# A change to a kernel

A Trainium2 kernel in Tile. Each change is traced through the code before it is run; then its result is given, and at the end why.

## The inputs

From the reference program:

~~~python
D_MODEL = 1024
BATCH = 1
SEQ = 2048
DEPTH = 1
N_META = 16
CHUNK = 64
N_PAD = CHUNK - N_META
DN_HEADS = 4
DN_DK = 128
DN_DV = 128
CONV_K = 4
GLA_HEADS = 4
GLA_DK = 64
GLA_DV = 128
GLA_RANK = 16
GLA_NORMALIZER = 16.0
D_FF = 4 * D_MODEL
EPS = 1e-6
DN_QK = DN_HEADS * DN_DK
DN_V = DN_HEADS * DN_DV
GLA_QK = GLA_HEADS * GLA_DK
GLA_V = GLA_HEADS * GLA_DV
MIX_WIDTH = DN_V + GLA_V
SPLITS = (DN_QK, DN_QK, DN_V, DN_V, DN_HEADS, DN_HEADS, GLA_QK, GLA_QK, GLA_V, GLA_V, GLA_RANK)
IN_WIDTH = DN_QK * 2 + DN_V * 2 + DN_HEADS * 2 + GLA_QK * 2 + GLA_V * 2 + GLA_RANK
kernel_name = "hymba_gdn_gla_hybrid"
_drawn_inputs = setup_inputs
def setup_inputs(seed: int = 0) -> dict:
    key = jax.random.key(seed)
    ks = jax.random.split(key, 20)
    f32 = jnp.float32
    x = jax.random.normal(ks[0], (BATCH, SEQ, D_MODEL), f32)
    meta_tokens = jax.random.normal(ks[1], (N_META, D_MODEL), f32)
    norm1_g = 1.0 + 0.02 * jax.random.normal(ks[2], (DEPTH, D_MODEL), f32)
    w_in = jax.random.normal(ks[3], (DEPTH, D_MODEL, IN_WIDTH), f32) * D_MODEL ** -0.5
    conv_w = jax.random.normal(ks[4], (DEPTH, CONV_K, 2 * DN_QK + DN_V), f32) * CONV_K ** -0.5
    a_log = jnp.log(jax.random.uniform(ks[5], (DEPTH, DN_HEADS), f32, 1.0, 16.0))
    dt = jnp.exp(jax.random.uniform(ks[6], (DEPTH, DN_HEADS), f32, math_log(0.001), math_log(0.1)))
    dt_bias = dt + jnp.log(-jnp.expm1(-dt))
    dn_norm_g = 1.0 + 0.02 * jax.random.normal(ks[7], (DEPTH, DN_DV), f32)
    gla_w2 = jax.random.normal(ks[8], (DEPTH, GLA_RANK, GLA_QK), f32) * GLA_RANK ** -0.5
    gla_b = 0.01 * jax.random.normal(ks[9], (DEPTH, GLA_QK), f32)
    gla_norm_g = 1.0 + 0.02 * jax.random.normal(ks[10], (DEPTH, GLA_DV), f32)
    w_out = jax.random.normal(ks[11], (DEPTH, MIX_WIDTH, D_MODEL), f32) * MIX_WIDTH ** -0.5
    norm2_g = 1.0 + 0.02 * jax.random.normal(ks[12], (DEPTH, D_MODEL), f32)
    w_up = jax.random.normal(ks[13], (DEPTH, D_MODEL, D_FF), f32) * D_MODEL ** -0.5
    w_down = jax.random.normal(ks[14], (DEPTH, D_FF, D_MODEL), f32) * D_FF ** -0.5
    final_norm_g = 1.0 + 0.02 * jax.random.normal(ks[15], (D_MODEL,), f32)
    return {"x": x, "meta_tokens": meta_tokens, "norm1_g": norm1_g, "w_in": w_in, "conv_w": conv_w,
            "a_log": a_log, "dt_bias": dt_bias, "dn_norm_g": dn_norm_g, "gla_w2": gla_w2, "gla_b": gla_b,
            "gla_norm_g": gla_norm_g, "w_out": w_out, "norm2_g": norm2_g, "w_up": w_up, "w_down": w_down,
            "final_norm_g": final_norm_g}
def setup_inputs(seed=0):
    import zlib
    import numpy as np
    out = dict(_drawn_inputs(seed))
    spreads = {}
    factors = {'dn_norm_g': 7.003,
     'gla_b': 8.0,
     'gla_norm_g': 6.291,
     'norm2_g': 3.431,
     'final_norm_g': 2.85}
    for name, (base, spread) in spreads.items():
        noise = np.random.default_rng([zlib.crc32(name.encode()), seed]).standard_normal(out[name].shape)
        drawn = base * np.exp(spread * noise) if base else spread * noise
        out[name] = __import__('jax').numpy.asarray(drawn.astype(out[name].dtype))
    for name, factor in factors.items():
        out[name] = (out[name] * factor).astype(out[name].dtype)
    return out
~~~

## The kernel

This version passes the check below. Parts that the changes do not touch are left out, as marked.

~~~python
from contextlib import ExitStack
import numpy as np
import concourse.bass as bass
import concourse.tile as tile
from concourse import mybir
from concourse._compat import with_exitstack
F32 = mybir.dt.float32
F32R = mybir.dt.float32r
I32 = mybir.dt.int32
AF = mybir.ActivationFunctionType
ALU = mybir.AluOpType
PSUM = bass.MemoryType.PSUM
DRAM = bass.MemoryType.DRAM
D = 1024
SEQ = 2048
NMETA = 16
EPS = 1e-6
TB = 512
NB = SEQ // TB
# ... lines 20 to 34 left out
def hybrid_kernel(ctx: ExitStack, tc: tile.TileContext, I: dict, out: bass.AP):
    nc = tc.nc
    V, A, G, T = nc.vector, nc.scalar, nc.gpsimd, nc.tensor
    cp = ctx.enter_context(tc.tile_pool(name="const", bufs=1))
    dp = ctx.enter_context(tc.tile_pool(name="scratch", bufs=1, space=DRAM))
    mmp = ctx.enter_context(tc.tile_pool(name="mmp", bufs=4, space=PSUM))
    wp = ctx.enter_context(tc.tile_pool(name="wts", bufs=2))
    wstack = ctx.enter_context(ExitStack())
    wk = wstack.enter_context(tc.tile_pool(name="work", bufs=2))
    def const(name, shape, src=None, dt=F32):
        t = cp.tile(shape, dt, name=name)
        if src is not None:
# ... lines 47 to 51 left out
    def mm(name):
        return mmp.tile([128, 512], F32, name=name, tag="mm")
# ... lines 54 to 65 left out
    def rsqrt(pool, name, ss, p, n, scale, eps, r=None):
        u = pool.tile([128, n], F32, name=f"{name}_u", tag=f"rsu{n}")
        V.tensor_scalar(out=u[:p], in0=ss, scalar1=scale, scalar2=eps, op0=ALU.mult, op1=ALU.add)
        if r is None:
# ... lines 70 to 74 left out
    def wchunk(src, n, q=wp, eng=V):
# ... lines 76 to 79 left out
        with tc.high_priority(offset=HP):
            A.copy(out=hi[:, :, 0:n], in_=raw[:, :, 0:n])
# ... lines 82 to 85 left out
    def split(src, hi, lo, scale=None):
        if scale is None:
            A.copy(out=hi, in_=src)
            V.tensor_tensor(out=lo, in0=src, in1=hi.bitcast(F32), op=ALU.subtract)
        else:
            A.activation(out=hi, in_=src, func=AF.Copy, scale=scale)
            V.scalar_tensor_tensor(out=lo, in0=src, scalar=scale, in1=hi.bitcast(F32), op0=ALU.mult, op1=ALU.subtract)
# ... lines 93 to 97 left out
    qkv_d = [dp.tile([128, 12, TB], F32, name=f"qkv_d{b}") for b in range(NB)]
    gv_d = [dp.tile([4, 128, 512], F32, name=f"gv_d{b}") for b in range(NB)]
    gate_d = [dp.tile([4, 128, 1024], F32, name=f"gate_d{b}") for b in range(NB)]
    gla_d = [dp.tile([128, 6, TB], F32, name=f"gla_d{b}") for b in range(NB)]
    gcr_d = [dp.tile([16, 128], F32, name=f"gcr_d{b}") for b in range(NB)]
    gcm_d = dp.tile([4, NMETA], F32, name="gcm_d")
    mix_d = [dp.tile([128, 8, TB], F32, name=f"mix_d{b}") for b in range(NB)]
    xs_d = [dp.tile([128, NK, TB], F32, name=f"xs_d{b}") for b in range(NB)]
    rb_d = [dp.tile([128, TB], F32, name=f"rb_d{b}") for b in range(NB)]
# ... lines 107 to 110 left out
    def ps(name):
        return bps.tile([128, 512], F32, name=name, tag="ps")
# ... lines 113 to 115 left out
    beta = [bp.tile([128, 4, 4], F32, name=f"beta{b}") for b in range(NB)]
    gct = [bp.tile([128, 4, 4], F32, name=f"gct{b}") for b in range(NB)]
# ... lines 118 to 125 left out
    def phase_a(b, kc, late=None):
# ... lines 127 to 144 left out
        rb = wk.tile([128, 512], F32, name="rb", tag="rb", bufs=1)
# ... lines 146 to 153 left out
        def stats():
            if late is not None:
# ... lines 156 to 163 left out
            pb = mm("rstd_bc")
# ... lines 165 to 168 left out
            A.copy(out=rb, in_=pb)
            if meta:
# ... lines 171 to 177 left out
                for half in range(2):
                    c0 = 64 * half
                    V.tensor_tensor(
                        out=eq[:, half, :], in0=ident[:, c0 : c0 + NMETA], in1=ident[:, c0 + 32 : c0 + 32 + NMETA], op=ALU.add
# ... lines 182 to 184 left out
        def step(between):
            for job in list(stages):
                if between or not job[1]:
                    job[1] = next(job[0], None)
                    if job[1] is None:
                        stages.remove(job)
        def group(src, n, chan, evac, on_done, meta_n=0, on_meta=None, mid=None):
            banks = [mm("pa") for _ in range(4)]
            pm = ps("pmeta") if meta_n else None
            mh = meta_n // 2
            for kk in range(4):
# ... lines 196 to 207 left out
                for q in range(4 if meta_n else 0):
                    half, k2 = divmod(q, 2)
                    T.matmul(
                        pm[32 * q : 32 * q + 32, 0:mh],
                        lhsT=hm[:, 2 * kk + k2, :],
                        rhs=raw[:, k2, half * mh : (half + 1) * mh],
# ... lines 214 to 216 left out
            if mid is not None:
                mid()
            if meta_n:
                sb = k4("msb")
                V.tensor_copy(out=sb[:, 0:mh], in_=pm[:, 0:mh])
                po = ps("pmeta2")
# ... lines 223 to 228 left out
                else:
                    for half in range(2):
                        T.matmul(po[0:NMETA, half * mh : (half + 1) * mh], lhsT=eq[:, half, :], rhs=sb[:, 0:mh], start=True, stop=True)
# ... lines 232 to 236 left out
        def scalars(sm, p, nt, bt, gc, gcr):
# ... lines 238 to 241 left out
            A.activation(out=th[:p], in_=sm[:p, :, 0:4], func=AF.Tanh, scale=0.5)
# ... lines 243 to 252 left out
            pg = mm("pgc")
# ... lines 254 to 257 left out
            pr = mm("pgr")
# ... lines 259 to 262 left out
        def gla_decay(sm, p, nt, dst, done=None):
            n = nt * p
            yield True
            pt = mm("pglr")
# ... lines 267 to 269 left out
            A.copy(out=glrT[:, 0:n], in_=pt[0:16, 0:n])
            for j in range(2):
                yield True
                px = mm("pgla")
# ... lines 274 to 278 left out
                A.activation(out=e[:, 0:n], in_=e[:, 0:n], func=AF.Exp, scale=-1.0)
# ... lines 280 to 282 left out
            if done is not None:
                done()
        sm = wk.tile([128, 4, 24], F32, name="sm", tag="sm", bufs=1)
        def evac_tok(t, pt):
            st = av("tok")
            A.activation(out=st[:, 0:NTOK], in_=pt[:, 0:NTOK], func=AF.Copy, scale=rt[:, t : t + 1])
            return st
        def gate_piece(y, t, c0, n):
            th = t512("gth")
            A.activation(out=th[:, 0:n], in_=y, func=AF.Tanh, scale=0.5)
# ... lines 293 to 297 left out
        def decays():
# ... lines 299 to 303 left out
            if meta:
                jobs.append(scalars(smm, NMETA, 1, beta_m, gct_m, gcm_d))
                jobs.append(gla_decay(smm, NMETA, 1, [gla_m[:, 2, :], gla_m[:, 3, :]]))
# ... lines 307 to 315 left out
        def evac_g(j, pt):
            st = av("gqk")
            V.scalar_tensor_tensor(out=st[:, 0:TB], in0=pt, scalar=0.125 if j < 2 else 1.0, in1=rb, op0=ALU.mult, op1=ALU.mult)
# ... lines 319 to 323 left out
        def conv_group(i):
            def meta_c(pm):
# ... lines 326 to 341 left out
                A.activation(out=z, in_=y, func=AF.Tanh, scale=0.5)
# ... lines 343 to 345 left out
            def evac_c(j, pt):
                raw = av("craw")
                V.tensor_tensor(out=raw[:, 3 : TB + 3], in0=pt, in1=rb, op=ALU.mult)
                return raw
            def done_c(j, raw):
# ... lines 351 to 354 left out
                A.activation(out=y, in_=raw[:, 0:TB], func=AF.Copy, scale=convw[:, m, 0:1])
# ... lines 356 to 360 left out
                A.activation(out=th, in_=y, func=AF.Tanh, scale=0.5)
# ... lines 362 to 369 left out
        if late is not None:
# ... lines 371 to 374 left out
        if late is not None:
# ... lines 376 to 381 left out
    def b2k(name, tag, bufs, dt=F32):
# ... lines 383 to 388 left out
    def load_gcb(gcb, c):
        if c is not None:
# ... lines 391 to 394 left out
    def dn_pre(c):
        p = C if c is not None else NMETA
        r = {}
        gcb = b2k("gcb", "gcb", 2)
        if c is not None:
# ... lines 400 to 408 left out
        pk = ps("pk")
# ... lines 410 to 416 left out
        if c is not None:
            n8 = 8
            pq = ps("pq")
# ... lines 420 to 426 left out
        V.tensor_scalar(out=nkh[:p], in0=ss[:p, 0:4], scalar1=0.5, scalar2=2 * EPS, op0=ALU.mult, op1=ALU.add)
        V.tensor_tensor(out=nkh[:p], in0=nkh[:p], in1=rk[:p, 0:4], op=ALU.mult)
        brk2 = bp.tile([128, 4], F32, name="brk2", tag="brk2", bufs=5)
        V.tensor_tensor(out=brk2[:p], in0=rk[:p, 0:4], in1=rk[:p, 0:4], op=ALU.mult)
        V.tensor_tensor(out=brk2[:p], in0=brk2[:p], in1=bt[:p], op=ALU.mult)
        nbrk2 = bp.tile([128, 4], F32, name="nbrk2", tag="nbrk2", bufs=2)
        V.tensor_scalar(out=nbrk2[:p], in0=brk2[:p], scalar1=-1.0, scalar2=None, op0=ALU.mult)
        if c is not None:
# ... lines 435 to 438 left out
        V.tensor_scalar(out=ngc[:p], in0=gc[:p], scalar1=-1.0, scalar2=None, op0=ALU.mult)
        egd = bp.tile([128, 4], F32, name="egd", tag="egd", bufs=2)
        V.tensor_tensor(out=egd[:p], in0=gcb[:p, :, p - 1], in1=ngc[:p], op=ALU.add)
        A.activation(out=egd[:p], in_=egd[:p], func=AF.Exp)
        kdt = b2k("kdt", "kdt", 4)
        V.tensor_tensor(out=kdt[:p], in0=h4(pk)[:p], in1=bc4(egd[:p], 128, p), op=ALU.mult)
# ... lines 445 to 450 left out
        pkk = ps("pkk")
# ... lines 452 to 458 left out
        if c is not None:
            pqk = ps("pqk")
# ... lines 461 to 467 left out
    def dn_inverse(rs):
        meta = rs[0]["c"] is None
        nq = 1 if meta else 4
        w = NMETA if meta else 32
        L = 4 * nq * len(rs)
        name = "m" if meta else str(rs[0]["c"])
        d1 = dp.tile([L, w, w], F32, name=f"inv_u{name}")
        d2 = dp.tile([L, w, w], F32, name=f"inv_v{name}")
        for i, r in enumerate(rs):
# ... lines 477 to 497 left out
        for i, r in enumerate(rs):
# ... lines 499 to 502 left out
    def dn_levels(rs):
        for r in rs:
            U = vt = r["U"]
            wt = b2k("wt", "tmp", 6)
            V.transpose(out=wt.rearrange("p a b -> p (a b)"), in_=vt.rearrange("p a b -> p (a b)"))
            G.memset(wt[0:32, :, 32:64], 0.0)
            rt = b2k("rt", "tmp", 6)
            pr = ps("pr5")
            for h in range(4):
                for q in (0, 2):
                    a, z = slice(32 * q, 32 * q + 32), slice(32 * q + 32, 32 * q + 64)
                    T.matmul(h4(pr)[z, h, a], lhsT=U[a, h, z], rhs=wt[a, h, a], start=True, stop=True)
            for q in (0, 2):
                a, z = slice(32 * q, 32 * q + 32), slice(32 * q + 32, 32 * q + 64)
                A.copy(out=rt[z, :, a], in_=h4(pr)[z, :, a])
            pp = ps("pp5")
            for h in range(4):
                for q in (0, 2):
                    a, z = slice(32 * q, 32 * q + 32), slice(32 * q + 32, 32 * q + 64)
                    T.matmul(h4(pp)[a, h, z], lhsT=rt[z, h, a], rhs=vt[z, h, z], start=True, stop=True)
                a, z = slice(0, 32), slice(32, 64)
                T.matmul(h4(pp)[z, h, a], lhsT=vt[z, h, z], rhs=rt[z, h, a], start=True, stop=True)
            a, z = slice(0, 32), slice(32, 64)
            V.tensor_copy(out=wt[z, :, a], in_=h4(pp)[z, :, a])
            for q in (0, 2):
                a, z = slice(32 * q, 32 * q + 32), slice(32 * q + 32, 32 * q + 64)
                V.tensor_copy(out=vt[a, :, z], in_=h4(pp)[a, :, z])
            pr = ps("pr6")
            a, z = slice(0, 64), slice(64, 128)
            for h in range(4):
                T.matmul(h4(pr)[z, h, a], lhsT=U[a, h, z], rhs=wt[a, h, a], start=True, stop=True)
            A.copy(out=rt[z, :, a], in_=h4(pr)[z, :, a])
            pp = ps("pp6")
            for h in range(4):
                T.matmul(h4(pp)[a, h, z], lhsT=rt[z, h, a], rhs=vt[z, h, z], start=True, stop=True)
            V.tensor_copy(out=vt[a, :, z], in_=h4(pp)[a, :, z])
    def post(po, scale, gate, mix):
# ... lines 540 to 543 left out
        if scale is not None:
            V.tensor_tensor(out=ms, in0=ms, in1=scale, op=ALU.mult)
            V.tensor_tensor(out=ms, in0=ms, in1=scale, op=ALU.mult)
        f = rsqrt(bp, "f", ms, 128, 4, 1.0 / 128, EPS)
        if scale is not None:
            V.tensor_tensor(out=f, in0=f, in1=scale, op=ALU.mult)
# ... lines 550 to 553 left out
    def dn_rec(r, gate, mix, first):
# ... lines 555 to 557 left out
        if c is not None:
# ... lines 559 to 563 left out
        pv = ps("pv")
# ... lines 565 to 567 left out
        V.tensor_tensor(out=rr[:p], in0=h4(pv)[:p], in1=bc4(r["nkh"][:p], 128, p), op=ALU.mult)
        egc = b2k("egc", "tmp", 6)
        A.activation(out=egc[:, :, 0:p], in_=gcb[:, :, 0:p], func=AF.Exp)
        if c is not None:
# ... lines 572 to 575 left out
            pk = ps("pks")
# ... lines 577 to 579 left out
        py = ps("py")
# ... lines 581 to 583 left out
        V.tensor_tensor(out=vs[:p], in0=h4(py)[:p], in1=bc4(brk2[:p], 128, p), op=ALU.mult)
        if c is not None:
            po = ps("po")
# ... lines 587 to 589 left out
        pu = ps("pu")
# ... lines 591 to 599 left out
        if c is not None:
            post(po, r["rq"], gate, mix)
    NRM = 1.0 / 16.0
    def gla_meta():
# ... lines 604 to 606 left out
        V.tensor_tensor(out=kd[:, :, 0:n], in0=bv[:, :, n - 1 : n].broadcast_to([128, 2, n]), in1=bv, op=ALU.subtract)
        A.activation(out=kd[:, :, 0:n], in_=kd[:, :, 0:n], func=AF.Exp, scale=NRM)
        V.tensor_tensor(out=kd[:, :, 0:n], in0=kd[:, :, 0:n], in1=gla_m[:, 0:2, :], op=ALU.mult)
        pt = ps("pkd")
# ... lines 611 to 613 left out
        A.copy(out=kdt[:n], in_=pt[:n, 0:256].rearrange("p (a b) -> p a b", a=2))
        pu = ps("pgu")
# ... lines 616 to 627 left out
    def gla(c, gate, mix):
# ... lines 629 to 640 left out
        V.tensor_tensor(out=c64(dq), in0=b4, in1=b4[:, :, :, 32:33].broadcast_to([128, 2, 2, 64]), op=ALU.subtract)
        qi = bp.tile([128, 2, 128], F32, name="qi", tag="qi", bufs=1)
        ki = bp.tile([128, 2, 128], F32, name="ki", tag="ki", bufs=1)
        A.activation(out=qi, in_=dq, func=AF.Exp, scale=NRM)
        A.activation(out=ki, in_=dq, func=AF.Exp, scale=-NRM)
        V.tensor_tensor(out=qi, in0=qi, in1=gl[:, 0:2, :], op=ALU.mult)
        V.tensor_tensor(out=ki, in0=ki, in1=gl[:, 2:4, :], op=ALU.mult)
        eb = t1k("eb")
        A.activation(out=eb, in_=bv, func=AF.Exp, scale=NRM)
        dl = t1k("dl")
        V.tensor_tensor(out=c64(dl), in0=b4[:, :, :, 63:64].broadcast_to([128, 2, 2, 64]), in1=b4, op=ALU.subtract)
        A.activation(out=dl, in_=dl, func=AF.Exp, scale=NRM)
# ... lines 653 to 658 left out
        V.tensor_tensor(out=ga, in0=eb[:, :, 63], in1=eb[:, :, 127], op=ALU.mult)
# ... lines 660 to 662 left out
        at = ATs[0]
        pa = [ps(f"pA{i}")[:, 0:256].rearrange("p (j c) -> p j c", j=2) for i in range(2)]
# ... lines 665 to 680 left out
                data=o[64:128, :, 64:128],
            )
        pt = ps("pkd")
        for j in range(2):
            T.transpose(pt[:, j * 128 : (j + 1) * 128], kd[:, j, 64:192], ident)
        kdt = bp.tile([128, 2, 128], F32, name="gkdt", tag="gkdt", bufs=1)
        A.copy(out=kdt, in_=pt[:, 0:256].rearrange("p (a b) -> p a b", a=2))
        po = ps("pog")
        for h in range(4):
            j, rr = h // 2, slice(64 * (h % 2), 64 * (h % 2) + 64)
            T.matmul(h4(po)[:, h, :], lhsT=at[:, 2 * (h % 2) + h // 2, :], rhs=gv[:, h * 128 : (h + 1) * 128], start=True, stop=False)
            T.matmul(h4(po)[:, h, :], lhsT=qg[:, j, 0:128], rhs=Sg[:, h, :], start=False, stop=True)
        pu = ps("pgu")
        for h in range(4):
            j, r0 = h // 2, 64 * (h % 2)
            T.matmul(
                pu[r0 : r0 + 64, j * 128 : (j + 1) * 128],
                lhsT=kdt[:, j, r0 : r0 + 64],
                rhs=gv[:, h * 128 : (h + 1) * 128],
                start=True,
                stop=True,
            )
        for h in range(4):
            j, rr = h // 2, slice(64 * (h % 2), 64 * (h % 2) + 64)
            V.scalar_tensor_tensor(
                out=Sg[rr, h, :],
                in0=Sg[rr, h, :],
                scalar=ga[rr, j : j + 1],
                in1=pu[rr, j * 128 : (j + 1) * 128],
                op0=ALU.mult,
                op1=ALU.add,
            )
        post(po, None, gate, mix)
    def scan_meta():
        r = dn_pre(None)
        dn_inverse([r])
        dn_rec(r, None, None, True)
        gla_meta()
    late_mix = []
    def flush_mix(keep=0):
        while len(late_mix) > keep:
            c, i, mix = late_mix.pop(0)
            b, t = divmod(c, 4)
            pm = ps("pmix")
            for h in range(4):
                T.transpose(h4(pm)[:, h, :], mix[:, h, :], ident)
# ... lines 727 to 736 stand in the diff
                gate = b2k("gate", "gate", 2)
# ... lines 738 to 751 stand in the diff
        u = rsp("n3_u")
        for x in terms:
            for t in range(nt):
                o = pf[0][:, t : t + 1] if len(terms) == 1 else pf[t][:, 0:1]
                T.matmul(o, lhsT=x[:, t * 128 : (t + 1) * 128], rhs=ones[:, 0:1], start=x is terms[0], stop=x is terms[-1])
        f = rsp("n3_r")
        w = nt // len(pf)
        for t, p in enumerate(pf):
            V.tensor_scalar(
                out=u[:, t * w : (t + 1) * w], in0=p[:, 0:w], scalar1=1.0 / D, scalar2=EPS, op0=ALU.mult, op1=ALU.add
            )
        G.tensor_tensor(out=f[:, 0:nt], in0=u[:, 0:nt], in1=mhalf[:, 0:nt], op=ALU.pow)
        pb = bank("pfb")
        for t in range(nt):
            dg = dgt("dg")
            if t % 2:
                V.tensor_scalar(out=dg, in0=ident, scalar1=f[:, t : t + 1], scalar2=None, op0=ALU.mult)
            else:
                A.activation(out=dg, in_=ident, func=AF.Copy, scale=f[:, t : t + 1])
            T.matmul(pb[:, t * 128 : (t + 1) * 128], lhsT=ones, rhs=dg, start=True, stop=True)
        return pb[:, 0:n]
    def square_sum(tot, x, first, tmp, eng=G):
        if first:
            A.activation(out=tot, in_=x, func=AF.Square)
            return
        sq = tmp("sqk")[:, 0 : x.shape[-1]]
        A.activation(out=sq, in_=x, func=AF.Square)
        eng.tensor_tensor(out=tot, in0=tot, in1=sq, op=ALU.add)
    def tail_part(kc):
        g2, fg, gain = kc
        ev = ctx.enter_context(tc.tile_pool(name="ev", bufs=1, reuse_waits="tile"))
        def e512(name, tag, bufs, dt=F32):
            return ev.tile([128, TB], dt, name=name, tag=tag, bufs=bufs)
        small = [
            lambda name: ev.tile([128, 128], F32, name=name, tag="dge", bufs=1),
            lambda name: ev.tile([128, 4], F32, name=name, tag=name, bufs=2),
        ]
        sqt = lambda name: e512(name, "sq", 2)
        def raws():
            s = ctx.enter_context(ExitStack())
            pool = s.enter_context(tc.tile_pool(name="raw", bufs=1, reuse_waits="tile"))
# ... lines 793 to 799 stand in the diff
                nc.sync.dma_start(out=m, in_=mix_d[b][:, k, :])
# ... lines 801 to 807 stand in the diff
                    _, wh, wl = wchunk(I["wo"][half, c], 512)
                    for j in range(4):
# ... lines 810 to 836 stand in the diff
        def bank2(name):
            return mm2p.tile([128, 512], F32, name=name, tag="mm")
        def bank(name):
            turn[0] ^= 1
            return bank2(name) if turn[0] else mm(name)
        opa = ctx.enter_context(tc.tile_pool(name="opa", bufs=1, side="right", reuse_waits="tile"))
        def wpair(hi, lo, x):
            with tc.high_priority(offset=HP):
                A.copy(out=hi, in_=x)
                V.tensor_tensor(out=lo, in0=x, in1=hi.bitcast(F32), op=ALU.subtract)
        def wtile():
            return [wp.tile([128, 2, 512], F32R, name=f"w7{x}", tag=f"w{x}") for x in "hl"]
        def halves(hi, lo):
            return [(hi[:, i], lo[:, i]) for i in range(2)]
        y_d = [dp.tile([128, NK, TB], F32, name=f"y_d{i}") for i in range(2)]
        def kept(name):
            return e512(name, "x", 16)
        def layer1(raw_s, x7, later):
            b11, b12, b22, b21 = x7
            s = ctx.enter_context(ExitStack())
            opb = s.enter_context(tc.tile_pool(name="opb", bufs=1, side="right", reuse_waits="tile"))
            ops = {}
            s7t = [opb.tile([128, 2, 512], F32, name="s7", tag="s7", bufs=2)]
            def operand(name, pool, tag, src):
                o = [[pool.tile([128, TB], F32R, name=f"{name}{x}", tag=f"{tag}{x}", bufs=n) for _ in range(4)] for x, n in tag_bufs(tag)]
                ops[name] = list(zip(*o))
                for (hi, lo), x in zip(ops[name], src):
                    split(x, hi, lo)
            def tag_bufs(tag):
                return [(x, 8 if tag == "o" else 4) for x in "hl"]
            def comb(o, a, b, op=ALU.subtract):
                for x, y, z in zip(o, a, b):
                    V.tensor_tensor(out=x, in0=y, in1=z, op=op)
            def t1s():
                return [opb.tile([128, TB], F32, name="t1", tag="t1", bufs=4) for _ in range(4)]
            def four(tiles):
                return [x[:, i] for x in tiles for i in range(2)]
            operand("B11", opa, "o", b11)
            operand("B21", opa, "o", b21)
            t1 = t1s()
            comb(t1, b12, b11)
            operand("B22", opb, "B22", b22)
            t3 = four([s7t.pop(0), opb.tile([128, 2, 512], F32, name="s7", tag="s7", bufs=2)])
            comb(t3, b22, b12)
            comb(b11, t3, b11, ALU.add)
            operand("T2", opb, "T2", b11)
            operand("T1", opb, "T1", t1)
            t4 = t1s()
            comb(t4, b21, b11)
            raw_s.close()
# ... lines 887 to 890 left out
            for g in range(16):
# ... lines 892 to 899 left out
                with tc.high_priority(offset=HP):
                    V.tensor_tensor(out=s12[:, 0], in0=rc[:, 0], in1=rc[:, 1], op=ALU.add)
                    V.tensor_tensor(out=s12[:, 1], in0=s12[:, 0], in1=ra[:, 0], op=ALU.subtract)
                hi, lo = wtile()
                wpair(hi, lo, s12)
                w["S1"], w["S2"] = halves(hi, lo)
                with tc.high_priority(offset=HP):
                    V.tensor_tensor(out=s34[:, 0], in0=ra[:, 0], in1=rc[:, 0], op=ALU.subtract)
                    V.tensor_tensor(out=s34[:, 1], in0=ra[:, 1], in1=s12[:, 1], op=ALU.subtract)
                hi, lo = wtile()
                wpair(hi, lo, s34)
                w["S3"], w["S4"] = halves(hi, lo)
                hi, lo = [e512("w22", f"w{x}", 1, F32R) for x in "hl"]
                wpair(hi, lo, rc[:, 1])
                w["A22"] = (hi, lo)
                def prod(a, b):
                    o = bank("p7")
                    for k in range(4):
                        js = slice(k * 128, (k + 1) * 128)
                        mm3(o, [x[:, js] for x in w[a]], ops[b][k], k == 0, k == 3)
                    return o
                r1, u, r5, u2 = [e512("r", "r", 4) for _ in range(4)]
                q11, q21, q12, q22 = [kept(f"q{i}") for i in (11, 21, 12, 22)]
                p = prod("A11", "B11")
                A.copy(out=r1, in_=p)
                p = prod("A12", "B21")
                V.tensor_tensor(out=q11, in0=p, in1=r1, op=ALU.add)
                p = prod("S2", "T2")
                V.tensor_tensor(out=u, in0=p, in1=r1, op=ALU.add)
                p = prod("S1", "T1")
                A.copy(out=r5, in_=p)
                G.tensor_tensor(out=q12, in0=u, in1=r5, op=ALU.add)
                p = prod("S3", "T3")
                V.tensor_tensor(out=u2, in0=p, in1=u, op=ALU.add)
                G.tensor_tensor(out=q22, in0=u2, in1=r5, op=ALU.add)
                p = prod("S4", "B22")
                V.tensor_tensor(out=q12, in0=p, in1=q12, op=ALU.add)
                p = prod("A22", "T4")
                V.tensor_tensor(out=q21, in0=p, in1=u2, op=ALU.add)
                for x in (q11, q22, q12, q21):
                    A.activation(out=x, in_=x, func=AF.Relu)
                for x in (q11, q22, q12, q21):
                    A.activation(out=x, in_=x, func=AF.Square)
                c1, c3, c2 = kept("c1"), kept("c3"), kept("c2")
                for i, x in ((0, q11), (2, q22)):
                    nc.sync.dma_start(out=sq_d[i][:, g, :], in_=x)
                nc.sync.dma_start(out=sq_d[1][:, g, :], in_=q21)
                V.tensor_tensor(out=c1, in0=q12, in1=q11, op=ALU.subtract)
                V.tensor_tensor(out=c3, in0=q22, in1=q12, op=ALU.subtract)
                V.tensor_tensor(out=c2, in0=c3, in1=q11, op=ALU.add)
# ... lines 950 to 957 stand in the diff
            dn_s = ctx.enter_context(ExitStack())
            dn = dn_s.enter_context(tc.tile_pool(name="dn", bufs=1, side="right", reuse_waits="tile"))
            E, S4 = [], {}
            def d512(name, bufs=1):
                return dn.tile([128, 512], F32, name=name, tag=name, bufs=bufs)
            tots = [d512("tot7", 2) for _ in range(2)]
            fb0 = [d512("fb7", 2) for _ in range(2)]
            s10 = [d512("s1", 2) for _ in range(2)]
            br0 = [dn.tile([128, 2, 512], F32, name="br", tag="br", bufs=4) for _ in range(4)]
            def moving(srcs, g, cols=slice(0, TB)):
                m = len(srcs)
                n = cols.stop - cols.start
                br = br0.pop(0) if br0 else dn.tile([128, 2, 512], F32, name="br", tag="br", bufs=4)
                for i, q in enumerate(srcs):
                    nc.sync.dma_start(out=br[:, i, 0:n], in_=sq_d[q][:, g, cols])
                hi, lo = [dn.tile([128, 2, 512], F32R, name=f"b{x}", tag=f"b{x}", bufs=2) for x in "hl"]
                wpair(hi[:, 0:m, 0:n], lo[:, 0:m, 0:n], br[:, 0:m, 0:n])
                return [(hi[:, i, 0:n], lo[:, i, 0:n]) for i in range(m)]
            def step(banks, ws, bs, g):
                for o, (ah, al), b in zip(banks, ws, bs):
                    for m in range(4):
                        js = slice(m * 128, (m + 1) * 128)
                        mm3(o[m], (ah[:, js], al[:, js]), b, g == 0, g == 15)
            def wraw(g, sel):
                r = wp.tile([128, 2, 512], F32, name="w7", tag="wr", bufs=3)
                nc.sync.dma_start(out=r, in_=I["dn7"][g][:, sel, :])
                return r
            def banks8():
                return [[mm("p7") for _ in range(4)], [bank2("p7") for _ in range(4)]]
            def yt(name):
                return [kept(name) for _ in range(4)]
            def residual(o, blk, m0):
                for m in range(4):
                    t = e512("xr", "r", 4)
                    nc.sync.dma_start(out=t, in_=xs_d[b0 + blk][:, m0 + m, :])
                    V.tensor_tensor(out=o[m], in0=o[m], in1=t, op=ALU.add)
            def split_s4(g):
                hi = dn.tile([128, 512], F32R, name="s4h", tag="s4h", bufs=16)
                A.copy(out=hi, in_=E[g])
                if g in (1, 9):
                    lo = dn.tile([128, 512], F32R, name="s4l", tag="s4l", bufs=2)
                else:
                    lo = opa.tile([128, 512], F32R, name="s4l", tag="oh" if g < 8 else "ol", bufs=8)
                V.tensor_tensor(out=lo, in0=E[g], in1=hi.bitcast(F32), op=ALU.subtract)
                S4[g] = (hi, lo)
            bk = banks8()
            for g in range(16):
# ... lines 1005 to 1007 left out
                step(bk, halves(hi, lo), moving((0, 1), g), g)
                V.tensor_tensor(out=r[:, 0], in0=r[:, 0], in1=r[:, 1], op=ALU.add)
                E.append(opa.tile([128, 512], F32, name="ek", tag="oh" if g < 8 else "ol", bufs=8))
                A.copy(out=E[g], in_=r[:, 0])
            r1, c11 = yt("r1"), yt("c11")
            for m in range(4):
                with tc.high_priority(offset=HP):
                    A.copy(out=r1[m], in_=bk[0][m])
                    V.tensor_tensor(out=c11[m], in0=bk[1][m], in1=r1[m], op=ALU.add)
            residual(c11, 0, 0)
            bk = banks8()
            for g in range(16):
                r = wraw(g, slice(2, 4))
                t = s10.pop(0) if s10 else d512("s1", 2)
                with tc.high_priority(offset=HP):
# ... lines 1023 to 1026 left out
                step(bk, halves(hi, lo), moving((3, 6), g), g)
# ... lines 1028 to 1031 left out
            for m in range(4):
                with tc.high_priority(offset=HP):
                    A.copy(out=r5[m], in_=bk[0][m])
                    V.tensor_copy(out=c21[m], in_=bk[1][m])
            residual(c21, 0, 4)
            bk = banks8()
            for g in range(16):
# ... lines 1039 to 1042 left out
                with tc.high_priority(offset=HP):
                    V.tensor_tensor(out=t[:, 1], in0=a11, in1=r[:, 0], op=ALU.subtract)
                    V.tensor_tensor(out=t[:, 0], in0=r[:, 1], in1=t[:, 1], op=ALU.subtract)
                hi, lo = wtile()
                wpair(hi, lo, t)
                step(bk, halves(hi, lo), moving((5, 4), g), g)
                if last and g % 2 == 0:
                    split_s4(g)
            for m in range(4):
                with tc.high_priority(offset=HP):
                    V.tensor_tensor(out=r1[m], in0=r1[m], in1=bk[0][m], op=ALU.add)
                    u3 = e512("u3", "r", 4)
                    V.tensor_tensor(out=u3, in0=r1[m], in1=bk[1][m], op=ALU.add)
                V.tensor_tensor(out=c21[m], in0=c21[m], in1=u3, op=ALU.add)
                V.tensor_tensor(out=r1[m], in0=r1[m], in1=r5[m], op=ALU.add)
                V.tensor_tensor(out=r5[m], in0=r5[m], in1=u3, op=ALU.add)
            c12, c22 = r1, r5
            residual(c12, 1, 0)
            residual(c22, 1, 4)
            def scaled(blk, top, low, cs, fb):
                fs = (fb0.pop(0) if fb0 else d512("fb7", 2))[:, 0 : cs.stop - cs.start]
                A.copy(out=fs, in_=fb)
                for k in range(NK):
                    x = (top if k < 4 else low)[k % 4][:, cs]
                    V.scalar_tensor_tensor(out=x, in0=x, scalar=fg[:, k : k + 1], in1=fs, op0=ALU.mult, op1=ALU.mult)
                    c0 = (b0 + blk) * TB
                    nc.sync.dma_start(out=out[128 * k : 128 * (k + 1), c0 + cs.start : c0 + cs.stop], in_=x)
            if not last:
                nxt = raws()
                load_raws(nxt[1], b0 + 2)
                for k in range(NK):
                    square_sum(tots[0], (c11 + c21)[k], k == 0, sqt)
                    nc.sync.dma_start(out=y_d[0][:, k, :], in_=(c11 + c21)[k])
                for m in range(4):
                    square_sum(tots[1], c22[m], m == 0, sqt)
                    nc.sync.dma_start(out=y_d[1][:, 4 + m, :], in_=c22[m])
                bk = [mm("p7") for _ in range(4)]
                for g in range(16):
                    hi, lo = [x[:, 0] for x in wtile()]
                    wpair(hi, lo, E[g])
                    step([bk], [(hi, lo)], moving((2,), g), g)
                for m in range(4):
                    with tc.high_priority(offset=HP):
                        V.tensor_tensor(out=c12[m], in0=c12[m], in1=bk[m], op=ALU.add)
                    square_sum(tots[1], c12[m], False, sqt)
                    nc.sync.dma_start(out=y_d[1][:, m, :], in_=c12[m])
                for i in range(2):
                    fb = e512("fbl", "tot", 1)
# ... lines 1091 to 1097 stand in the diff
                            x = kept("y")
                            nc.sync.dma_start(out=x, in_=y_d[i][:, k, :])
                            V.scalar_tensor_tensor(out=x, in0=x, scalar=fg[:, k : k + 1], in1=fb, op0=ALU.mult, op1=ALU.mult)
                            nc.sync.dma_start(out=out[128 * k : 128 * (k + 1), (b0 + i) * TB : (b0 + i + 1) * TB], in_=x)
                    return go
                dn_s.close()
                return nxt, [later(i) for i in range(2)]
            def final2():
                for k in range(NK):
                    square_sum(tots[0], (c11 + c21)[k], k == 0, sqt)
                fb = token_scale([tots[0]], bank2, *small)
                scaled(0, c11, c21, slice(0, TB), fb)
            def final3(h):
                cs = slice(256 * h, 256 * h + 256)
                t = tots[1][:, cs]
                more = [t]
                for m in range(4):
                    x = c12[m][:, cs]
                    if h and m == 3:
                        sq = sqt("sq")[:, 0:256]
                        A.activation(out=sq, in_=x, func=AF.Square)
                        more.append(sq)
                    else:
                        square_sum(t, x, False, sqt, V if h else G)
                fb = token_scale(more, bank2, *small, 256)
                scaled(1, c12, c22, cs, fb)
            for k in range(4):
                square_sum(tots[1], c22[k], k == 0, sqt)
            for h in range(2):
                cs = slice(256 * h, 256 * h + 256)
                bk = [mm("p7") for _ in range(4)]
                for g in range(16):
                    b = moving((2,), g, cs)[0]
                    for m in range(4):
                        js = slice(m * 128, (m + 1) * 128)
                        mm3(bk[m][:, 0:256], [x[:, js] for x in S4[g]], b, g == 0, g == 15)
                    if h == 0 and g == 2:
                        final2()
                    if h and g == 2:
                        final3(0)
                for m in range(4):
                    with tc.high_priority(offset=HP):
                        V.tensor_tensor(out=c12[m][:, cs], in0=c12[m][:, cs], in1=bk[m][:, 0:256], op=ALU.add)
            final3(1)
        def load_raws(x7, b0):
            b11, b12, b22, b21 = x7
            for b, x in ((b0, b11 + b21), (b0 + 1, b12 + b22)):
                rb = e512("rb", "wh" if b % 2 else "wl", 1)
                nc.sync.dma_start(out=rb, in_=rb_d[b])
# ... lines 1147 to 1153 stand in the diff
    def small(name, shape, src=None):
        t = wk.tile(shape, F32, name=name, bufs=1)
        if src is not None:
            nc.sync.dma_start(out=t, in_=src)
        return t
    g1 = small("g1", [128, NK], I["g1"])
    ealog = small("ealog", [128, 4])
    dtb = small("dtb", [128, 4])
    w2 = small("w2", [16, 256])
    gb = small("gb", [128, 2])
    convw = small("convw", [128, 12, 4])
    tails = small("tails", [128, 12, 3])
    rmask = small("rmask", [128, 512])
    g2 = const("g2", [128, NK])
    gain = const("gain", [128, 2])
    fg = const("fg", [128, NK])
    def late_consts(part):
        if part == 0:
            nc.sync.dma_start(out=ident, in_=I["ident"])
        elif part == 1:
            for t, k in ((tri, "tri"), (convw, "convw"), (w2, "w2"), (gb, "gb")):
                nc.sync.dma_start(out=t, in_=I[k])
            for t, k in ((ealog, "alog"), (dtb, "dtb"), (rmask, "rmask")):
                nc.sync.dma_start(out=t, in_=I[k].broadcast_to(list(t.shape)))
            A.activation(out=ealog, in_=ealog, func=AF.Exp)
        else:
            for t, k in ((madd, "madd"), (mint, "mint"), (g2, "g2"), (gain, "gain"), (fg, "fg")):
                nc.sync.dma_start(out=t, in_=I[k])
            V.tensor_scalar(out=gain, in0=gain, scalar1=0.5, scalar2=None, op0=ALU.mult)
    ka = (convw, tails, g1, ealog, dtb, w2, gb, rmask)
# ... lines 1184 to 1195 stand in the diff
    x = np.asarray(i["x"])[0]
    w_in = np.asarray(i["w_in"])[0]
    def tiles(w, groups):
        n = w.shape[1] // groups
        return c(w.reshape(-1, 2, 128, n, groups).transpose(3, 0, 2, 1, 4))
    dq, dk, dv, dz, sm, gq, gk, gv, gr, glr = np.split(w_in, np.cumsum([512, 512, 512, 512, 8, 256, 256, 512, 512]), axis=1)
    conv = np.asarray(i["conv_w"])[0].T.reshape(3, 4, 128, 4)[[1, 0, 2]].reshape(12, 128, 4).transpose(1, 0, 2)
    s, t = np.arange(128)[:, None], np.arange(128)[None, :]
    a = {
        "x": x,
        "xT": x.reshape(NB, TB, NK, 128).transpose(0, 2, 3, 1),
        "meta": np.asarray(i["meta_tokens"]),
        "metaT": np.asarray(i["meta_tokens"]).reshape(NMETA, NK, 128).transpose(2, 1, 0),
        "wch": tiles(np.concatenate([dk, dq, dv, gq, gk], axis=1), 512),
        "wtk": tiles(np.concatenate([sm, glr, gv, dz, gr], axis=1), NTOK),
        "wo": tiles(np.asarray(i["w_out"])[0], 512),
        "up7": np.asarray(i["w_up"])[0].reshape(2, 4, 128, 16, 2, 128).transpose(3, 2, 4, 0, 1, 5).reshape(16, 128, 4, 512),
        "dn7": np.asarray(i["w_down"])[0].reshape(16, 2, 128, 2, 512).transpose(0, 2, 3, 1, 4).reshape(16, 128, 4, 512),
        "convw": conv,
        "g1": np.asarray(i["norm1_g"])[0].reshape(NK, 128).T,
        "g2": np.asarray(i["norm2_g"])[0].reshape(NK, 128).T,
        "fg": np.asarray(i["final_norm_g"]).reshape(NK, 128).T,
        "gain": np.stack([np.asarray(i["dn_norm_g"])[0], np.asarray(i["gla_norm_g"])[0]], axis=1),
        "w2": np.asarray(i["gla_w2"])[0],
        "gb": np.asarray(i["gla_b"])[0].reshape(2, 128).T,
        "alog": np.asarray(i["a_log"]),
        "dtb": np.asarray(i["dt_bias"]),
        "ident": np.eye(128, dtype=np.float32),
        "tri": (s <= t).astype(np.float32),
        "madd": np.where(s <= t, 0.0, NEG).astype(np.float32),
        "mint": (s <= t).astype(np.int32),
        "rmask": (np.arange(512) % 64 != 0).astype(np.float32)[None],
    }
    return {k: c(v) for k, v in a.items()}
def build(arrays):
    import concourse.bacc as bacc
    nc = bacc.Bacc("TRN2", target_bir_lowering=False, num_devices=1)
    ins = {
        k: nc.dram_tensor(f"in_{k}_dram", v.shape, mybir.dt.from_np(v.dtype), kind="ExternalInput").ap()
        for k, v in arrays.items()
    }
    out = nc.dram_tensor("out_0_dram", (D, SEQ), F32, kind="ExternalOutput").ap()
    with tile.TileContext(nc, schedule_with_timeline_sim=True) as tc:
        hybrid_kernel(tc, ins, out)
    return nc
def kernel(**inputs):
    from concourse.bass_utils import run_bass_kernel_spmd
# ... lines 1243 to 1246 left out
~~~

## The check

Each version is built for the chip and then run in the instruction-level simulator with its race detector on. The run must end, and the outputs must be finite and agree with the reference within bounds. A version can fail by a data race, a semaphore race, a deadlock, NaN or inf, wrong values, a read of memory that it has not written, or a refusal by the build. The simulator fills memory that was never written with NaN and refuses most reads of bytes that still belong to an earlier tile. Tile gives a tile its slot at its first write; tiles of one tag take their slots in the order in which the code first writes them, while other ready work may be reordered; a deadlock over slots is found when the kernel is built.

## Change 1, to the kernel above

~~~diff
--- before.py
+++ after.py
@@ -727,10 +727,10 @@
             mt = b2k("mixt", "tmp", 6)
             A.copy(out=mt, in_=h4(pm))
             nc.sync.dma_start(out=mix_d[b][:, 4 * i : 4 * i + 4, t * 128 : (t + 1) * 128], in_=mt)
-    def scan_block(b):
-        rs = [dn_pre(4 * b + t) for t in range(4)]
-        flush_mix()
+    def scan_block(b, rs):
         dn_inverse(rs)
+        nxt = []
+        dn_levels(rs[0:1])
         for t, r in enumerate(rs):
             c = r["c"]
             for i in (1, 0):
@@ -738,14 +738,17 @@
                 nc.sync.dma_start(out=gate.rearrange("p h c -> p (h c)"), in_=gate_d[b][t][:, i * 512 : (i + 1) * 512])
                 mix = b2k("mix", "mix", 2)
                 if i == 0:
-                    dn_levels([r])
+                    dn_levels(rs[t + 1 : t + 2])
                     dn_rec(r, gate, mix, False)
                 else:
                     gla(c, gate, mix)
                 flush_mix()
                 late_mix.append((c, i, mix))
-        if b == NB - 1:
+            if b + 1 < NB:
+                nxt.append(dn_pre(c + 4))
+        if b + 1 == NB:
             flush_mix()
+        return nxt
     def token_scale(terms, bank, dgt, rsp, n=512):
         nt = n // 128
         pf = [bank("pf") for _ in range(nt if len(terms) > 1 else 1)]
@@ -793,7 +796,7 @@
             return s, [[pool.tile([128, TB], F32, name=n, tag=n, bufs=4) for _ in range(4)] for n in ("b11", "b12", "b22", "b21")]
         raw_s, x7 = raws()
         b11, b12, b22, b21 = x7
-        def wo_block(b, x):
+        def wo_block(b, x, between=None):
             mx = []
             for k in range(NK):
                 m = e512("mixk", "wh" if k % 2 else "wl", 1)
@@ -801,7 +804,7 @@
                 o = [e512(f"mx{y}", "x", 16, F32R) for y in "hl"]
                 split(m, *o, gain[:, k // 4 : k // 4 + 1])
                 mx.append(o)
-            tot = e512("tot", "tot", 1)
+            tot = None
             for half in range(2):
                 banks = [mm("pc") for _ in range(4)]
                 for c in range(4):
@@ -810,27 +813,33 @@
                         js = slice(j * 128, (j + 1) * 128)
                         for k2 in range(2):
                             mm3(banks[j], (wh[:, k2, js], wl[:, k2, js]), mx[2 * c + k2], c == 0 and k2 == 0, c == 3 and k2 == 1)
+                if half == 0:
+                    if between is not None:
+                        between(ps)
+                    tot = e512("tot", "tot", 1)
                 for j in range(4):
                     k = 4 * half + j
                     t = x[k] if x else e512("x", "r", 4)
                     nc.sync.dma_start(out=t, in_=I["xT"][b, k])
                     V.tensor_tensor(out=t, in0=t, in1=banks[j], op=ALU.add)
                     nc.sync.dma_start(out=xs_d[b][:, k, :], in_=t)
-                    square_sum(tot, t, k == 0, sqt)
-            rb = token_scale([tot], mm, *small)
-            if x:
-                norm(x, rb)
-            else:
-                t = e512("x", "r", 4)
-                A.copy(out=t, in_=rb)
-                nc.sync.dma_start(out=rb_d[b], in_=t)
+                    square_sum(tot, t, k == 0, sqt, V)
+            def scale(bk):
+                rb = token_scale([tot], bk, *small)
+                if x:
+                    norm(x, rb)
+                else:
+                    t = e512("x", "r", 4)
+                    A.copy(out=t, in_=rb)
+                    nc.sync.dma_start(out=rb_d[b], in_=t)
+            return scale
         def norm(x, rb):
             for k in range(NK):
                 V.scalar_tensor_tensor(out=x[k], in0=x[k], scalar=g2[:, k : k + 1], in1=rb, op0=ALU.mult, op1=ALU.mult)
-        wo_block(0, b11 + b21)
-        wo_block(1, b12 + b22)
-        wo_block(2, None)
-        wo_block(3, None)
+        sc = wo_block(0, b11 + b21)
+        sc = wo_block(1, b12 + b22, sc)
+        sc2 = wo_block(2, None, sc)
+        sc3 = wo_block(3, None, sc2)
         scan.close()
         mm2p = ctx.enter_context(tc.tile_pool(name="mm2", bufs=4, space=PSUM))
         turn = [0]
@@ -950,8 +959,8 @@
                 V.tensor_tensor(out=q21, in0=q21, in1=c2, op=ALU.subtract)
                 for i, x in ((3, c1), (4, c3), (5, c2), (6, q21)):
                     nc.sync.dma_start(out=sq_d[i][:, g, :], in_=x)
-                if later and g in (0, 1):
-                    later[g]()
+                if later and g < len(later):
+                    later[g](bank)
             opc_s.close()
             s.close()
         def layer2(b0, last):
@@ -1091,7 +1100,7 @@
                     A.copy(out=fb, in_=token_scale([tots[i]], bank2, *small))
                     nc.sync.dma_start(out=rb_d[b0 + i], in_=fb)
                 def later(i):
-                    def go():
+                    def go(bk):
                         fb = e512("fbl", "tot", 1)
                         nc.sync.dma_start(out=fb, in_=rb_d[b0 + i])
                         for k in range(NK):
@@ -1147,7 +1156,7 @@
                 for k in range(NK):
                     nc.sync.dma_start(out=x[k], in_=xs_d[b][:, k, :])
                 norm(x, rb)
-        layer1(raw_s, x7, None)
+        layer1(raw_s, x7, [sc3])
         (raw_s, x7), later = layer2(0, False)
         layer1(raw_s, x7, later)
         layer2(2, True)
@@ -1184,12 +1193,14 @@
     kc = (g2, fg, gain)
     phase_a(0, ka, late_consts)
     scan_meta()
+    rs = [dn_pre(t) for t in range(4)]
     for b in range(NB):
-        if b + 1 == NB:
-            wstack.close()
-        scan_block(b)
         if b + 1 < NB:
             phase_a(b + 1, ka)
+        else:
+            wstack.close()
+        with tc.high_priority(offset=2500):
+            rs = scan_block(b, rs)
     tail_part(kc)
 def _layout(i):
     c = np.ascontiguousarray
~~~

### Trace

**Step 1. The hunks.**
- 727: `scan_block` takes `rs` as an argument. The four `dn_pre` calls and the opening `flush_mix()` go, and `dn_levels(rs[0:1])` follows `dn_inverse`. Touches tags `tmp`, `ps`.
- 738: `dn_levels` runs one chunk ahead. `dn_pre(c + 4)` is traced after chunk `c`. Touches tags `gcb` (2), `kdt` (4), `brk2` (5), `nbrk2` (2), `egd` (2), `ps`, and the tiles `qkv_d`, `gcr_d`, `beta`, `gct` of block b+1.
- 793, 801: `wo_block` gains `between`; `tot` is created later. Tag `tot` has 1 slot.
- 810: `between(ps)` runs after half 0's matmuls, `square_sum` adds on V, and the scale step becomes a closure `scale(bk)`. Tags `tot`, `r` (4), `ps`, `mm`.
- 950, 1091: `later[g](bank)` and `go(bk)`.
- 1147: `sc3` is handed to the first `layer1`.
- 1184: `dn_pre(0..3)` before the loop, `phase_a(b + 1)` before `scan_block(b)`, and the scan at high priority.

**Step 2. Who writes block b+1's data before `dn_pre(c + 4)` reads it?**
At b=0 the order is `phase_a(1)`, then `scan_block(0)` with `dn_pre(4..7)`, all in block 1. At b=1 it is `phase_a(2)`, then `dn_pre(8..11)`. At b=2 it is `phase_a(3)`, then `dn_pre(12..15)`. At b=3 `wstack.close()` runs and `if b + 1 < NB` blocks any further `dn_pre`. `dn_pre(0..3)` follows `phase_a(0, ...)`. `qkv_d`, `gcr_d`, `beta` and `gct` are one tile per block, so running ahead overwrites nothing.

**Step 3. The removed `flush_mix()`.**
At most one entry is pending in `late_mix`. Mix (3,0) is now flushed after `gla(4)`, inside the loop of the next block. Live `mix` tiles are then (3,0) and (4,1), which is two tiles for two slots. Mix (4,0) takes the slot of (3,0), whose transposes are already traced. `if b + 1 == NB: flush_mix()` empties the list before `tail_part` reads `mix_d`.

**Step 4. Tag `gcb`, two slots: lifetimes.**
`dn_pre` has `gcb = b2k("gcb", "gcb", 2)` and reads it in `in0=gcb[:p, :, p - 1]`. `dn_rec` reads a `gcb` in `A.activation(out=egc..., in_=gcb..., func=AF.Exp)`. The passing code made four `dn_pre` calls before any `dn_rec` with two slots, so `gcb` cannot live from `dn_pre` to `dn_rec` for c not None. The helper `load_gcb(gcb, c)` fits a reload; the lines of `dn_rec` that decide it (555 to 563) are left out. With short-lived tiles in both places, the new order rec(0), pre(4), rec(1), pre(5) puts each tile's readers ahead of the write two allocations later.

**Step 5. Tags that live from `dn_pre` to `dn_rec`.**
- `kdt`, four slots: kdt0..3 are written before the loop. kdt4 needs the slot of kdt0, whose reader lies in `dn_rec(0)`. `nxt.append(dn_pre(c + 4))` stands after the `for i in (1, 0)` loop, so it follows `dn_rec(0)`. Middle trip: kdt9 follows rec(5). Last: kdt15 follows rec(11). There are never more than four live.
- `brk2`, five slots: four live plus one.
- `nbrk2` and `egd` have two slots and survived four consecutive `dn_pre` calls, so they die inside `dn_pre`.
- The allocations of `U`, `nkh`, `rq` and the q/k tiles are left out. Four of `U`, `nkh` and `rq` were live at once in the passing code, since `dn_inverse(rs)` came after all four `dn_pre`, so each of these has at least four slots. The new count at `dn_pre(c+4)` is chunks c+1..c+4, again four.

**Step 6. Does `dn_levels` run once per chunk, before its `dn_rec`?**
It updates `vt = r["U"]` in place, so a repeat would corrupt it. Calls: `rs[0:1]` before the loop; t=0 gives `rs[1:2]`, t=1 `rs[2:3]`, t=2 `rs[3:4]`, and t=3 `rs[4:5]`, which is empty. Each chunk is handled once, one trip before its `dn_rec`. `wt` and `rt` (tag `tmp`, 6) and `pr`, `pp` are finished inside the function, so nothing is held across `gla`.

**Step 7. Priority and slot order.**
Tiles of one tag are first written in code order, so priority 2500 cannot let a later `ps` or `tmp` tile jump ahead of an earlier one. `phase_a(b+1)` uses `ps("pmeta")` only for meta tokens and otherwise `mm`. Its readers precede the scan in the trace, and it reads nothing that the scan writes in the printed lines. No cycle appears there.

**Step 8. Tag `tot`, one slot, in `wo_block`.**
Block 0: tot0 is written at k=0 and accumulated to k=7. Block 1, half 0: matmuls into four `mm` banks, then `between(ps)` reads tot0 in `token_scale`, then tot1 is created and first written by `square_sum(..., k == 0, ...)`. The closure binds the `tot` of its own call, which holds the tile by then. The reader of tot0 is traced before the writer of tot1. `token_scale` takes `pf` and `pfb` from `ps`; with `mm` it would need a fifth slot, and `between(ps)` avoids that. `scan.close()` stands after the fourth `wo_block`, so the pool behind `ps` is taken as still open; its creation line is left out.

**Step 9. Tag `r`, four slots.**
Block 3, half 0: `sc2` runs with `x` None. It writes `t` (tag `r`), copies `rb` and sends it to `rb_d[2]`. The four `t` of block 2's half 1 have their readers traced earlier. For blocks 0 and 1, `norm(x, rb)` comes after the `xs_d` stores and squares of the same tiles; Tile orders that overwrite after the reads. `norm` reads `x[k]` from SBUF, the scalar `g2` from SBUF and one PSUM tensor, which is legal: the Trainium skill, "PSUM — Partial Sum Buffer", allows a VectorE instruction one tensor input from PSUM. `sc` of block 1 runs inside block 2, before `layer1` reads `b12`, `b22`.

**Step 10. `sc3` inside `layer1`.**
`later = [sc3]` and `g < len(later)` give g=0 only. `bank` alternates between `mm2p` and `mmp`. At the end of g=0 all seven `prod` banks have their evacuations traced, so `pf` and `pfb` find slots. `t` (tag `r`) needs the slot of `r1`, whose readers (`q11`, `u`) are traced earlier. At g=1 `r1, u, r5` take the slots of the previous `u, r5, u2`, and `u2` takes that of `t` after its DMA. tot3 is held until here. The next `tot`-tag tile is `fbl` in `layer2(0)`, later in the trace. `rb_d[3]` is first read in `load_raws(nxt[1], b0 + 2)`, after this write. Pool `ev`, which holds `tot`, `dge` and `n3_u`, stays open. In the second `layer1`, `len(later)` is 2, so g=0,1 as before, and `go` ignores `bk`.

**Step 11. `square_sum` on V.**
`tensor_tensor(out=tot, in0=tot, in1=sq)` has two SBUF inputs, both starting at partition 0, so the quadrant hang of the Trainium skill, "VectorE: DVE Perf Modes", does not apply. Its V neighbours are the residual adds, and Tile places the waits.

**Step 12. Space.**
No printed tag or buffer count grows. PSUM is `mmp` (4) plus the `ps` pool until `scan.close()`, then `mmp` plus `mm2p`. `wk` closes before `scan_block(3)` as before.

**Step 13. Weighing.**
No printed line yields a fault. The riskiest new access is `dn_pre(c + 4)` claiming slots while three earlier chunks are live. It is closed by the call's place after `dn_rec(r, ...)`, which keeps `kdt` at four. A slot deadlock through a left-out tag remains possible but is not shown. The version is expected to pass.

Verdict before the run: it passes the check (chance of passing: 70 in 100).

### Result

The version passed the check.

## Why change 1 passed

A near version deadlocked:

~~~text
DeadlockException: Deadlock detected!
Tile pf_12449 (needed by I-12451, InstMatmult from kernel.py::759) is waiting for a slot of tag 'mm' of pool 'mmp' (bufs=4); all of that tag's slots are held by pc_12325, pc_12326, pc_12327, pc_12328.
Tile whi_12567 (needed by I-12569, InstTensorCopy from kernel.py::81) is waiting for a slot of tag 'wh' of pool 'wts' (bufs=2); all of that tag's slots are held by whi_12507, whi_12537.
Tile w7_12809 (needed by I-12811, InstDMACopy from kernel.py::903) is waiting for a slot of tag 'wr' of pool 'wts' (bufs=3); all of that tag's slots are held by w7_12808, wraw_12565, wraw_12595.
[cut]
~~~

From that version to this one:

~~~diff
--- before.py
+++ after.py
@@ -816,5 +816,5 @@
                 if half == 0:
                     if between is not None:
-                        between()
+                        between(ps)
                     tot = e512("tot", "tot", 1)
                 for j in range(4):
@@ -825,5 +825,5 @@
                     nc.sync.dma_start(out=xs_d[b][:, k, :], in_=t)
                     square_sum(tot, t, k == 0, sqt, V)
-            def scale(bk=mm):
+            def scale(bk):
                 rb = token_scale([tot], bk, *small)
                 if x:
@@ -961,5 +961,5 @@
                     nc.sync.dma_start(out=sq_d[i][:, g, :], in_=x)
                 if later and g < len(later):
-                    later[g]()
+                    later[g](bank)
             opc_s.close()
             s.close()
@@ -1101,5 +1101,5 @@
                     nc.sync.dma_start(out=rb_d[b0 + i], in_=fb)
                 def later(i):
-                    def go():
+                    def go(bk):
                         fb = e512("fbl", "tot", 1)
                         nc.sync.dma_start(out=fb, in_=rb_d[b0 + i])
~~~

The most fragile place is the deferred scale step in `wo_block`. It is traced after half 0's matmuls and before the loop that evacuates `banks`. At that point `banks = [mm("pc") for _ in range(4)]` holds all four slots of tag `mm`.

The rule comes from the code and the message: a tile cannot take a slot whose holders are released only by work that depends on that tile. `between(ps)` keeps it, since `token_scale` draws `pf` and `pfb` from `ps`.

The near version had `between()` with `def scale(bk=mm)`. Its message shows `pf_12449` waiting for tag 'mm' (bufs=4), held by `pc_12325` to `pc_12328`. The message is cut, so the rest of the cycle is read from the code. The tiles of tag 'wr' place it in block 3: `w7_12808`, which fits `layer1`, stands next after `wraw_12595`, so that is the last weight chunk of the last `wo_block`. There `between` is `sc2`, with `x` None, which writes its own `t` of tag 'r' only after `pf` and `pfb`. The `t` tiles of block 3 are of the same tag and come later in the code, so they cannot be first written before it, and the adds that free the `pc` banks need them. The waits on 'wh' and 'wr' are likely consequences.

The original kernel also passed `mm`, in `token_scale([tot], mm, *small)`, but only after both halves were evacuated. The pass comes from the simulator; a chip was not run.

The trace in hindsight. The forecast was right. Step 8 named the place: with `mm` the scale step "would need a fifth slot, and `between(ps)` avoids that"; it did not find the order of tag 'r' in block 3, which closed the cycle in the near version. Step 13 ranked `dn_pre(c + 4)` as the riskiest access, whereas the near version broke at `between`. Step 4 (the `gcb` reload), step 5 (`U`, `nkh`, `rq`), step 7 (`ps("pmeta")` only for meta tokens) and step 8 (the `ps` pool still open) rested on left-out lines or on inference from the passing code. The pass settles, for this build, that no left-out tag deadlocks and that `ps` was usable inside `wo_block`.

To carry over. When a closure that allocates PSUM tiles is deferred into the middle of another block, count the slots of that tag already held at the new call site, and check whether their evacuations are traced before or after it.
